# A change to a kernel

A Trainium2 kernel in Tile for eight cores. Each change is traced through the code before it is run; then its result is given, and at the end why.

## The inputs

From the reference program:

~~~python
D_MODEL = 1024
BATCH = 1
SEQ = 512
DEPTH = 2
EPS = 1e-6
D_FF = 2816
RET_HEADS = 4
RET_DK = 128
RET_DV = 256
RET_QK = RET_HEADS * RET_DK
RET_V = RET_HEADS * RET_DV
RET_CHUNK = 128
ROPE_BASE = 10000.0
DIL_CONFIGS = ((128, 1), (512, 4), (2048, 16))
DIL_HEADS_PER_GROUP = 4
DIL_HEADS = DIL_HEADS_PER_GROUP * len(DIL_CONFIGS)
DIL_DH = 128
DIL_WIDTH = DIL_HEADS * DIL_DH
DIL_OUT = DIL_HEADS_PER_GROUP * DIL_DH
N_BUCKETS = 32
MAX_DISTANCE = 1024
NEG = -1e30
IN_SIZES = (RET_QK, RET_QK, RET_V, RET_V, DIL_WIDTH, DIL_WIDTH, DIL_WIDTH, D_MODEL, D_MODEL)
IN_WIDTH = sum(IN_SIZES)
IN_SPLITS = tuple(int(s) for s in np.cumsum(IN_SIZES)[:-1])
kernel_name = "hybrid_retention_dilated_macaron_encoder"
_drawn_inputs = setup_float32
def setup_float32(seed: int = 0) -> dict:
    key = jax.random.key(0)
    ks = jax.random.split(key, 24)
    f32 = jnp.float32
    nrm = lambda k, shape, fan_in: jax.random.normal(k, shape, f32) * (fan_in ** -0.5)
    gain = lambda k, shape: 1.0 + 0.02 * jax.random.normal(k, shape, f32)
    decay_exp = (5.0 + jnp.arange(RET_HEADS, dtype=f32))[None, None, :] + \
        0.25 * jax.random.uniform(ks[9], (DEPTH, 2, RET_HEADS), f32)
    return {
        "x": jax.random.normal(ks[0], (BATCH, SEQ, D_MODEL), f32),
        "rel_bias": 0.2 * jax.random.normal(ks[1], (N_BUCKETS, DIL_HEADS), f32),
        "norm_ffn1": gain(ks[2], (DEPTH, D_MODEL)),
        "ffn1_gate": nrm(ks[3], (DEPTH, D_MODEL, D_FF), D_MODEL),
        "ffn1_up": nrm(ks[4], (DEPTH, D_MODEL, D_FF), D_MODEL),
        "ffn1_down": nrm(ks[5], (DEPTH, D_FF, D_MODEL), D_FF),
        "norm_mix": gain(ks[6], (DEPTH, D_MODEL)),
        "w_in": nrm(ks[7], (DEPTH, D_MODEL, IN_WIDTH), D_MODEL),
        "b_gate": 0.02 * jax.random.normal(ks[8], (DEPTH, 2 * D_MODEL), f32),
        "ret_decay_exp": decay_exp,
        "ret_norm": gain(ks[10], (DEPTH, RET_V)),
        "w_ret_o": nrm(ks[11], (DEPTH, RET_V, D_MODEL), RET_V),
        "dil_q_norm": gain(ks[12], (DEPTH, DIL_DH)),
        "dil_k_norm": gain(ks[13], (DEPTH, DIL_DH)),
        "w_dil_o": nrm(ks[14], (DEPTH, DIL_OUT, D_MODEL), DIL_OUT),
        "w_out": nrm(ks[15], (DEPTH, D_MODEL, D_MODEL), D_MODEL),
        "norm_ffn2": gain(ks[16], (DEPTH, D_MODEL)),
        "ffn2_gate": nrm(ks[17], (DEPTH, D_MODEL, D_FF), D_MODEL),
        "ffn2_up": nrm(ks[18], (DEPTH, D_MODEL, D_FF), D_MODEL),
        "ffn2_down": nrm(ks[19], (DEPTH, D_FF, D_MODEL), D_FF),
    }
def setup_float32(seed=0):
    import zlib
    import numpy as np
    out = dict(_drawn_inputs(seed))
    spreads = {}
    factors = {'rel_bias': 3.463,
     'norm_ffn1': 3.932,
     'norm_mix': 2.862,
     'b_gate': 8.0,
     'ret_norm': 6.281,
     'dil_q_norm': 8.0,
     'dil_k_norm': 8.0,
     'norm_ffn2': 5.128}
    for name, (base, spread) in spreads.items():
        noise = np.random.default_rng([zlib.crc32(name.encode()), seed]).standard_normal(out[name].shape)
        drawn = base * np.exp(spread * noise) if base else spread * noise
        out[name] = __import__('jax').numpy.asarray(drawn.astype(out[name].dtype))
    for name, factor in factors.items():
        out[name] = (out[name] * factor).astype(out[name].dtype)
    return out
def setup_inputs():
    return {k: jnp.asarray(v).astype(jnp.bfloat16) for k, v in setup_float32(0).items()}
~~~

## The kernel

This version passes the check below. Parts that the changes do not touch are left out, as marked.

~~~python
import functools
import math
import numpy as np
import ml_dtypes
import concourse.bass as bass
from concourse.replica_groups import get_hbm_peer
from concourse import mybir
BF = mybir.dt.bfloat16
HF = mybir.dt.float16
F32 = mybir.dt.float32
AF = mybir.ActivationFunctionType
OP = mybir.AluOpType
# ... lines 13 to 17 left out
FAST = 24
L = 2
FT = [(0, 128), (128, 128), (256, 96)]
# ... lines 21 to 34 left out
def _t5_bucket(rel):
    nb, max_exact = 16, 8
    ret = np.where(rel > 0, nb, 0)
# ... lines 38 to 42 left out
def _consts():
# ... lines 44 to 60 left out
    rot = np.zeros((128, 128), np.float32)
# ... lines 62 to 70 left out
    eye = np.eye(128, dtype=np.float32)
    return dict(hot=hot.astype(bf), cs=cs, rot=rot.astype(np.float16), delta=delta.reshape(2, 128, 1024).astype(np.float16), eye32=eye, eyeh=eye.astype(np.float16), eye=eye.astype(bf), flip=eye[::-1].astype(bf))
def kernel(tc, ins, outs):
    nc = tc.nc
    V, S, T, G, SP = nc.vector, nc.scalar, nc.tensor, nc.gpsimd, nc.sync
    E = mybir.EngineType
    S.preload_act_table_set("natural_log_exp_and_others")
    C = {k: nc.inline_tensor(v, name="c_" + k) for k, v in _consts().items()}
# ... lines 79 to 87 left out
    with ExitStack() as es:
        def pool(name, bufs=1, space=None):
            kw = {} if space is None else {"space": space}
            return es.enter_context(tc.tile_pool(name=name, bufs=bufs, **kw))
        cp = pool("const")
        wp = pool("w")
        ap1 = pool("act1")
        ap2 = pool("act2", 2)
        ap3 = pool("act3", 3)
        dr = pool("dram", 1, DRAM)
        pm = pool("pm", 6, PSUM)
        pd_ = pool("pd", 2, PSUM)
        def mm(name, shape=(128, 512)):
            return pm.tile(list(shape), F32, name=name, tag="mm")
        def mm2(name):
            return pd_.tile([128, 512], F32, name=name, tag="m2")
        es.enter_context(tc.manual_schedule(engines={E.PE, E.Activation, E.DVE, E.SP}))
        STT = []
        for hf in range(2):
# ... lines 107 to 125 left out
        class Exchange:
# ... lines 127 to 129 left out
            def send(self, out, in_, pat="R p f -> S p R f", acquire=None):
# ... lines 131 to 133 left out
                self.cc.wait_inc(sem, inc, acquire=[out if acquire is None else acquire])
            def scatter(self, out, in_):
                sem = self.cc.sems[self.i]
                self.i += 1
                inc = self.cc.remote_dma_broadcast_einops(out, in_, remote_sem=sem, rearrange="R P S F -> S P R F")
                self.cc.wait_inc(sem, inc, acquire=[out])
            def pair(self, sends, acquire):
                sem = self.cc.sems[self.i]
                self.i += 1
                n = len(sends(0))
                for arm in tc.SwitchCoreId([E.Pool]):
                    peer = get_hbm_peer(arm.pa)
                    for there, here in sends(arm.logical % 2):
# ... lines 147 to 154 stand in the diff
        xt = [ap1.tile([128, 1024], BF, name=f"xt{r}", tag=["eg", "OQK", "PT", "QK"][r]) for r in range(4)]
        def load_x(rs):
            for r in rs:
                SP.dma_start(out=xt[r][:], in_=xr[r])
        load_x((0, 1))
        xc = ap1.tile([128, 4, 128], BF, name="xc", tag="OBR")
        G.dma_start(out=xc[:], in_=ins["x"][0].rearrange("(i r) d -> i r d", r=4)[:, :, bass.ds(gpid * 128, 128)])
        gn = cp.tile([128, 32], F32, name="gn")
        gnb = cp.tile([128, 32], BF, name="gnb")
        GC = {}
        V.memset(gnb[:], 0.0)
        def ld(key, src, n):
            c = ld.c
            for l in range(L):
                GC[key, l] = c + l * (n // L)
            G.dma_start(out=gnb[:, c:c + n], in_=src)
            ld.c += n
        ld.c = 0
        for nm in ("norm_mix", "norm_ffn2", "norm_ffn1"):
# ... lines 174 to 180 left out
        for l in range(L):
            GC["b", l] = ld.c
            G.dma_start(out=gnb[:, ld.c:ld.c + 2], in_=ins["b_gate"].rearrange("l (d c p) -> l c p d", d=2, c=8)[l, bass.ds(gpid, 1)].squeeze(0))
            ld.c += 2
        de = cp.tile([128, 4], BF, name="de")
        G.dma_start(out=de[:].rearrange("p (l d) -> p l d", l=2), in_=ins["ret_decay_exp"][:, :, bass.ds(gh, 1)].squeeze(2).partition_broadcast(128))
        dl = ap1.tile([128, 1024], HF, name="dl")
        G.dma_start(out=dl[:], in_=C["delta"][bass.ds(gj, 1), :, :].squeeze(0))
        rbl = cp.tile([35, 3], BF, name="rbl")
        G.dma_start(out=rbl[:], in_=C["eye"][93:128, 125:128])
        hot = ap1.tile([35, 1785], BF, name="hot", tag="EG")
        G.dma_start(out=hot[:], in_=C["hot"][bass.ds(gj, 1), :, :].squeeze(0))
        G.dma_start(out=rbl[0:32, :], in_=ins["rel_bias"].rearrange("b (g h) -> b g h", h=4)[:, :, bass.ds(gh, 1)].squeeze(2))
        cs = cp.tile([128, 2, 512], HF, name="cs")
        G.dma_start(out=cs[:], in_=C["cs"][:, :, :])
        cso = cp.tile([128, 2, 256], HF, name="cso")
        for qb in range(2):
            G.dma_start(out=cso[:, :, 128 * qb:128 * qb + 128], in_=C["cs"][:, :, bass.ds(gj * 128 + 256 * qb, 128)])
        def gcol(nm, l, d=0):
            c = GC[nm, l] + d
            return gn[:, c:c + 1]
# ... lines 202 to 213 stand in the diff
            wg = wp.tile([128, 8, 352], BF, name=f"wg{w}_{l}", tag=f"wg{w}")
            wu = wp.tile([128, 8, 352], BF, name=f"wu{w}_{l}", tag=f"wu{w}")
            last = (l, w) == (L - 1, 2)
            wd = wp.tile([128, 8, 3, 128] if last else [128, 3, 1024], BF, name=f"wd{w}_{l}", tag=f"wd{w}")
            gs = ins[f"ffn{w}_gate"][l].rearrange("(k p) f -> p k f", p=128)
            us = ins[f"ffn{w}_up"][l].rearrange("(k p) f -> p k f", p=128)
            n = 2 if (l, w) == (0, 1) else 4
            n = 2
# ... lines 222 to 231 stand in the diff
                ds = ds[:, bass.ds(spid * 128, 128)].rearrange("(r f) d -> f r d", r=8) if last else ds[bass.ds(spid * 352, 352), :]
            def downs():
                for m, (o, n) in enumerate(FT):
                    if last:
                        for r in range(0, 8, 4):
                            wload(wd[0:n, r:r + 4, m, :], ds[o:o + n, r:r + 4])
                    else:
# ... lines 239 to 243 left out
        def load_mix(l, after=None):
            wm = wp.tile([128, 8, WMC], BF, name=f"wm_{l}", tag="wm")
            ws = ins["w_in"][l].rearrange("(k p) c -> p k c", p=128)
            todo = []
            def ld(dst, n, src):
                if l == 0:
                    todo.append(lambda: wload(wm[:, :, dst:dst + n], ws[:, :, bass.ds(src, n)]))
# ... lines 251 to 256 left out
                if dst == CA:
                    for one in queue[-2:]:
                        tc.add_manual_dep(one, after.name, mybir.DependencyInfo(mybir.DependencyClass.Sync, mybir.DependencyReason.DATA), reason="the first mixer's exchanges go first")
# ... lines 260 to 273 left out
            def rest():
                for k in range(0, 8, 4):
                    wload(wro[:, k:k + 4], ins["w_ret_o"][l].rearrange("(k p) c -> p k c", p=128)[:, k:k + 4])
                wload(wdo[:], ins["w_dil_o"][l].rearrange("(k p) c -> p k c", p=128))
                for k in range(0, 8, 4):
                    wload(wo[:, k:k + 4], ins["w_out"][l].rearrange("(k p) c -> p k c", p=128)[:, k:k + 4])
            if l == 0:
                todo.append(rest)
                def more(n, after=None):
                    n0 = len(queue)
                    for _ in range(min(n, len(todo))):
                        todo.pop(0)()
                    if after is not None:
                        tc.add_manual_dep(queue[n0], after.name, mybir.DependencyInfo(mybir.DependencyClass.Sync, mybir.DependencyReason.DATA), reason="an exchange goes first")
# ... lines 288 to 291 left out
        wf1 = load_ffn(0, 1)
        wmix, more = load_mix(0)
# ... lines 294 to 301 left out
        of32 = cp.tile([128, 128], F32, name="of32")
        V.memset(of32[:], 1.0)
        eight = cp.tile([128, 1], F32, name="eight")
        V.memset(eight[:], -math.log(8.0))
        m32 = cp.tile([128, 1], HF, name="m32")
        V.memset(m32[:], 1.0 / 128)
        o128 = cp.tile([128, 128], BF, name="o128")
        V.memset(o128[:], 1.0 / 128)
        o256 = cp.tile([128, 128], BF, name="o256")
        V.memset(o256[:], 1.0 / 256)
        place = cp.tile([128, 4], BF, name="place")
        S.activation(place[:, bass.ds(aj, 1)], epst[:], AF.Copy)
        V.memset(place[:, bass.ds(vj + 2, 1)], 0.0)
        XN = newXN()
        fb = ap1.tile([3, 1785], BF, name="fb", tag="eg")
        gp = dr.tile([3, 1785], BF, name="gp")
        def bias_rows(i):
            w = min(510, 1785 - 510 * i)
            pb = mm(f"pb{i}")
            T.matmul(pb[0:3, 0:w], lhsT=rbl[:], rhs=hot[:, 510 * i:510 * i + w], start=True, stop=True)
            S.activation(fb[:, 510 * i:510 * i + w], pb[0:3, 0:w], AF.Copy)
        lc0 = cp.tile([128, 4], F32, name="lc0")
# ... lines 324 to 330 stand in the diff
                if h:
                    S.activation(junk[:], xh, AF.Square, accum_out=ss0[:, 4 + r:5 + r])
# ... lines 333 to 370 stand in the diff
        bt0 = cp.tile([128, 2, 512], BF, name="bt0")
        bt12 = cp.tile([128, 256], BF, name="bt12")
        DT = [cp.tile([128, 4, 256], BF, name=f"DT{l}") for l in range(L)]
        def setup_xres():
            ptt = mm("ptr").bitcast(BF)[:, 0:512].rearrange("p (a b) -> p a b", a=4)
            for r in range(4):
                T.transpose(ptt[:, r, :], xc[:, r, :], eye[:])
            V.tensor_copy(xres[:], ptt.rearrange("p a b -> p (a b)"))
        def setup_small():
            V.tensor_copy(gn[:], gnb[:])
            c0 = GC["dil_q_norm", 0]
            k0 = GC["dil_k_norm", 0]
            V.scalar_tensor_tensor(gn[:, c0:c0 + 2], gn[:, c0:c0 + 2], 128 ** -0.5, gn[:, k0:k0 + 2], OP.mult, OP.mult)
            c0 = GC["b", 0]
            V.tensor_scalar(gn[:, c0:c0 + 4], gn[:, c0:c0 + 4], -1.0, None, OP.mult)
            S.activation(lg[:], de[:], AF.Exp, scale=-math.log(2.0))
            S.activation(lg[:], lg[:], AF.Ln, bias=onet[:], scale=-1.0)
            V.tensor_scalar(lgn[:], lg[:], -1.0, None, OP.mult)
# ... lines 389 to 397 left out
        def setup_decay(l, c):
# ... lines 399 to 404 left out
            S.activation(DT[l][:, c, :], t1[:], AF.Exp, bias=kst[:])
        cnt = [0]
        def uid():
            cnt[0] += 1
            return cnt[0]
        def warm(ps, n):
            for _ in range(n):
                T.matmul(ps, lhsT=o128[:], rhs=bt12[:], start=True, stop=True, skip_group_check=True)
        def sigmoid(dst, src, scale=-1.0, mid=None, mid2=None):
            S.activation(dst, src, AF.Exp, scale=scale)
            if mid is not None:
                mid()
            S.activation(dst, dst, AF.Ln, bias=onet[0:dst.shape[0], :])
            if mid2 is not None:
                mid2()
# ... lines 420 to 435 stand in the diff
            q = scale.q[0:n, 256 * hf:256 * hf + 256]
            V.tensor_tensor(z, g[0:n, 0:256], q, OP.mult)
            if mid0 is not None:
                mid0()
            e = ap2.tile([128, 256], F32, name="e")
            sigmoid(e[0:n, :], z, scale=-8.0, mid=mid1, mid2=mid2)
            (G if zq is None else zq).tensor_tensor(w, z, q, OP.mult)
            H = ap1.tile([128, 256], HF, name=f"H{uid()}", tag=f"H{hf}{m}")
            p = ap2.tile([128, 256], F32, name="p")
            def prod():
                eng.tensor_tensor(p[0:n, :], e[0:n, :], w, OP.mult)
            def finish():
                V.tensor_tensor(H[0:n, :], p[0:n, :], u[0:n, 0:256], OP.mult)
            return H, prod, finish
        spare = []
        class Scale:
            def __init__(self):
# ... lines 453 to 473 stand in the diff
                self.new = Scale()
                self.sq = {}
                self.warm = 0
                self.mixer = False
                self.late0 = self.late1 = lambda: None
            def send(self, hf):
                c = slice(256 * hf, 256 * hf + 256)
                pl = ap1.tile([128, 256], HF, name=f"pl{uid()}", tag=f"pl{hf}")
                one = V.scalar_tensor_tensor(pl[:], xres[:, c], self.gain, self.prev.R[:, c], OP.mult, OP.mult).ins
                self.ex.send(self.XNn[:, hf], pl[:])
                return one
            def send_block(self, hf, b):
                c = slice(256 * hf + 128 * b, 256 * hf + 128 * b + 128)
                pl = ap1.tile([128, 128], HF, name=f"pl{uid()}", tag=f"plb{b}")
                V.scalar_tensor_tensor(pl[:], xres[:, c], self.gain, self.prev.R[:, c], OP.mult, OP.mult)
                self.ex.send(self.XNn[:, hf, :, 128 * b:128 * b + 128], pl[:])
            def square(self, hf):
                sq = self.sq[hf] = ap2.tile([128, 256], BF, name="nsq")
                return S.activation(sq[:], xres[:, 256 * hf:256 * hf + 256], AF.Square).ins
            def stats(self, hf, n=0):
                st = mm("st")
                warm(st[:, 0:256], n)
                T.matmul(st[:, 0:256], lhsT=o1[:], rhs=self.sq[hf][:], start=True, stop=True)
                row = ap1.tile([1, 256], BF, name="row")
                S.activation(row[:], st[0:1, 0:256], AF.Copy)
                self.ex.send(STT[hf][0:8, :], row[:], "R p f -> S (R p) f", acquire=STT[hf][:])
            def apply0(self, hf):
                c = slice(256 * hf, 256 * hf + 256)
                rp = mm("rp")
                T.matmul(rp[:, 0:256], lhsT=o1[:], rhs=STT[hf][:], start=True, stop=True)
                S.activation(self.new.L[:, c], rp[:, 0:256], AF.Ln, bias=epst[:], scale=1.0 / 1024)
            def apply1(self, hf):
                c = slice(256 * hf, 256 * hf + 256)
                V.tensor_tensor(self.new.q[:, c], self.new.L[:, c], self.prev.L[:, c], OP.subtract)
            def apply2(self, hf, eighth=False, R=True):
                c = slice(256 * hf, 256 * hf + 256)
                S.activation(self.new.q[:, c], self.new.q[:, c], AF.Exp, scale=-0.5, **(dict(bias=eight[:]) if eighth else {}))
                if R:
                    S.activation(self.new.R[:, c], self.new.L[:, c], AF.Exp, scale=-0.5)
            def apply(self, hf, eighth=False, R=True):
                self.apply0(hf)
                self.apply1(hf)
                self.apply2(hf, eighth, R)
        def ffn(XN, w, gain, XNn, before, first=False, FA=None, extra={}):
            wg, wu, wd = w
            def gate(gu, m, hf, mid=None):
                o, n = FT[m]
                for k in range(8):
                    if k == 4 and mid is not None:
                        mid()
                    T.matmul(gu[0:n, 0:256], lhsT=wg[:, k, o:o + n], rhs=XN[:, hf, k, :], start=k == 0, stop=k == 7)
            def up(u, m, hf):
                o, n = FT[m]
                for k in range(8):
# ... lines 528 to 544 stand in the diff
                    gate(g, m, hf, mid)
                    u = mm("uu")
# ... lines 547 to 553 stand in the diff
                dt_ = [None, None]
                def down(hf, ms):
                    if dt_[hf] is None:
                        dt_[hf] = [mm("dt") for _ in range(4)]
                    for m in ms:
                        o, n = FT[m]
                        for d in range(8):
                            ps = dt_[hf][d // 2][:, 256 * (d % 2):256 * (d % 2) + 256]
                            T.matmul(ps, lhsT=wd[0:n, m, 128 * d:128 * d + 128], rhs=Hs[hf][m][0:n, :], start=m == 0 and d % 2 == 0, stop=m == 2, skip_group_check=True)
                def parts(hf):
                    DS[hf] = ap1.tile([128, 8, 256], HF, name=f"DS{uid()}", tag="DS")
                    for i in range(4):
                        dst = DS[hf][:, 2 * i:2 * i + 2, :].rearrange("p a b -> p (a b)")
                        if i % 2:
                            last = V.tensor_copy(dst, dt_[hf][i][:]).ins
                        else:
                            S.activation(dst, dt_[hf][i][:], AF.Copy)
                    ex.scatter(RA[hf][:], DS[hf][:])
                    return last
                def arrive0(hf, between=()):
                    ra = RA[hf]
                    for i, n in enumerate((4, 2, 1)):
                        V.tensor_tensor(ra[:, 0:n, :], ra[:, 0:n, :], ra[:, n:2 * n, :], OP.add)
                        if i < len(between):
                            between[i]()
                    xs = xres[:, 256 * hf:256 * hf + 256]
                    V.scalar_tensor_tensor(xs, ra[:, 0, :], 32.0, xs, OP.mult, OP.add)
                    nx_[0].square(hf)
                def arrive1(hf):
                    return nx_[0].send(hf)
                def half(hf, gu, norm, late0, late1, stats):
                    p0, f0 = start(hf, 0, gu)
# ... lines 586 to 588 left out
                    gu = mms(hf, 1)
                    p1, f1 = start(hf, 1, gu)
                    if norm.mixer:
                        f0()
                        p1()
                        late1()
                        gu = mms(hf, 2)
                        p2, f2 = start(hf, 2, gu)
                    else:
                        p1()
                        gu = mms(hf, 2)
                        late0()
                        p2, f2 = start(hf, 2, gu, mid2=stats)
                        f0()
                        late1()
                    down(hf, (0,))
                    f1()
                    p2()
                    f2()
# ... lines 608 to 644 stand in the diff
                else:
                    g = mm2("gg")
                    if FA is not None:
                        warm(g[:, 0:256], before.warm - 2)
                        turn_x(0)()
                    else:
                        warm(g[:, 0:256], before.warm)
                    gu = mms(0, 0, g, lambda: before.apply(0, True, FA is None))
                    if FA is not None:
                        return last_part(wd, before, FA, mms, start, Hs, gu)
                    half(0, gu, before, before.late0, before.late1, (lambda: None) if before.mixer else lambda: before.stats(1))
                    nx = nx_[0] = Norm(ex, gain, XNn, before.new)
                    down(0, (1, 2))
                    parts(0)
                    half(1, mms(1, 0, None, lambda: before.apply(1, True)), nx, lambda: arrive0(0), lambda: arrive1(0), lambda: nx.stats(0))
                    down(1, (1, 2))
                    parts(1)
                nx.late0, nx.late1 = lambda: arrive0(1), lambda: arrive1(1)
                if first:
# ... lines 664 to 669 left out
        def last_part(wd, before, FA, mms, start, Hs, gu):
# ... lines 671 to 675 left out
            def down(hf, b, ms):
                dps[hf, b] = mm("dps")
                for m in ms:
                    o, n = FT[m]
                    for r in range(8):
                        T.matmul(dps[hf, b][:, 0:128], lhsT=HA[hf][m][0:n, r, 128 * b:128 * b + 128], rhs=wd[0:n, r, m, :], start=m == 0 and r == 0, stop=m == 2 and r == 7, skip_group_check=True)
# ... lines 682 to 687 left out
            p0, f0 = start(0, 0, gu)
            p0()
            before.late0()
            gu = mms(0, 1)
            before.late1()
            pt1 = turn_x(1)
            p1, f1 = start(0, 1, gu)
# ... lines 695 to 697 left out
            gu = mms(0, 2)
            before.apply0(1)
            p2, f2 = start(0, 2, gu, lambda: before.apply1(1), lambda: before.apply2(1, True, False))
# ... lines 701 to 706 left out
            q1, g1 = start(1, 1, mms(1, 1))
# ... lines 708 to 725 left out
                xt_[0] = ap1.tile([128, 512], F32, name="xt", tag="DS")
# ... lines 727 to 732 left out
        def mix(l, XN, w, gain, XNn, before):
            wm, wro, wdo, wo = w
            if True:
# ... lines 736 to 793 left out
                nx = Norm(ex, gain, XNn, before.new)
# ... lines 795 to 827 left out
                RK = ap1.tile([128, 512], HF, name="RK")
                K0 = ap1.tile([128, 512], HF, name="K0")
                RQ = ap1.tile([128, 256], HF, name="RQ")
                OQK = ap1.tile([128, 5, 256], HF, name="OQK")
                QK = ap1.tile([128, 5, 256], HF, name="QK")
                RQ0 = ap1.tile([128, 256], HF, name="RQ0")
                t1 = ap1.tile([128, 512], HF, name="rt1")
                t2 = ap1.tile([128, 512], HF, name="rt2")
# ... lines 836 to 882 left out
                eg = ap1.tile([128, 512], F32, name="eg", tag="sq1")
# ... lines 884 to 897 left out
                PT = ap1.tile([128, 4, 256], BF, name="PT")
# ... lines 899 to 911 left out
                ro = mm("ro")
# ... lines 913 to 916 left out
                for qb in range(2):
# ... lines 918 to 920 left out
                    for g in range(2):
                        T.matmul(s12[:, b + 128 * g:b + 128 * g + 128], lhsT=QK[:, 1 + g, qs], rhs=QK[:, 3 + g, qs], start=False, stop=True, skip_group_check=True)
                s0 = [mm("s0"), mm2("s0")]
                nmp = ap2.tile([128, 2], F32, name="nmp")
                nms = [None, None]
                def s0_mm(qb):
                    qs = slice(128 * qb, 128 * qb + 128)
                    T.matmul(s0[qb][:], lhsT=flip[:], rhs=bt0[:, qb, :], start=True, stop=False, skip_group_check=True)
                    T.matmul(s0[qb][:], lhsT=QK[:, 0, qs], rhs=K0[:], start=False, stop=True, skip_group_check=True)
                def s0_(qb):
                    nms[qb] = ap2.tile([128, 1], F32, name="nm")
                    V.tensor_reduce(nms[qb][:], s0[qb][:], AX.X, OP.max, negate=True)
                    V.tensor_tensor(nms[qb][:], nms[qb][:], nmp[:, qb:qb + 1], OP.min)
                V.tensor_reduce(nmp[:, 0:1], s12[:, 0:256], AX.X, OP.max, negate=True)
                def ve_out(b):
                    V.tensor_scalar(VE[:, bass.ds(vj, 1), b, :].squeeze(1), pvs[b][:, 0:192], qc[:, b:b + 1], None, OP.mult)
                s0_mm(0)
                s0_(0)
                ve_out(2)
                ro_(0)
# ... lines 941 to 949 stand in the diff
                OBD = ap1.tile([128, 256], HF, name="OBD")
                V12 = ap1.tile([128, 2, 2, 128], HF, name="V12")
                V0 = ap1.tile([128, 4, 128], HF, name="V0")
                OBR = ap1.tile([128, 2, 2, 128], HF, name="OBR")
                prs, dgs, dens = [None] * 2, [None] * 2, [None] * 2
                def soft(qb, between=None):
                    pr = ap2.tile([128, 768], HF, name="pr")
                    den = ap2.tile([128, 2], F32, name="den")
                    S.activation(pr[:, 0:512], s0[qb][:], AF.Exp, bias=nms[qb][:], accum_out=den[:, 0:1])
                    if between is not None:
                        between()
                    S.activation(pr[:, 512:768], s12[:, 256 * qb:256 * qb + 256], AF.Exp, bias=nms[qb][:], accum_out=den[:, 1:2])
                    prs[qb], dens[qb] = pr, den
                def soft2(qb):
# ... lines 964 to 966 left out
                    dgs[qb] = ap2.tile([128, 128], HF, name="dgh")
                    V.tensor_scalar(dgs[qb][:], eyeh[:], den[:, 0:1], None, OP.mult)
                def ret(qb):
                    V.tensor_tensor(OBR[:, qb], eg[:].rearrange("p (d b i) -> p d b i", d=2, b=2)[:, :, qb, :], rr[:, 128 * qb:128 * qb + 128].unsqueeze(1).to_broadcast([128, 2, 128]), OP.mult)
                    ex.send(OAR[qb][:].rearrange("p a b c -> p a (b c)"), OBR[:, qb].rearrange("p b c -> p (b c)"))
                def pv_(qb):
# ... lines 973 to 975 left out
                    return ptp, ap2.tile([128, 6, 128], HF, name="pts")
                def pv_out(pp, c, eng):
                    put(pp[1][:, 3 * c:3 * c + 3, :].rearrange("p a b -> p (a b)"), pp[0][c][:, 0:384], eng)
                def ov_(qb, pts):
# ... lines 980 to 984 left out
                    for i in range(6):
                        lv = V0[:, i, :] if i < 4 else V12[:, i - 4, qb, :]
                        T.matmul(ov[:, 0:128], lhsT=lv, rhs=pts[:, i, :], start=i == 0, stop=i == 5)
                    V.tensor_copy(OBD[:, 128 * qb:128 * qb + 128], ov[:, 0:128])
                    ex.send(OAD[qb][:], OBD[:, 128 * qb:128 * qb + 128])
                s0_mm(1)
                pg[1] = mm("pg")
                gate_mms = [functools.partial(T.matmul, pg[1][:, 256 * i:256 * i + 256], lhsT=wm[:, k, c:c + 128], rhs=XN[:, 1, k, :], start=k == 0, stop=k == 7, skip_group_check=True) for i, c in enumerate((CGA, CGB)) for k in range(8)]
                def more_gates(n):
                    for _ in range(n):
                        gate_mms.pop(0)()
                more_gates(5)
                def ret_square():
                    S.activation(rsq[:], ro[:], AF.Square)
                    for d in range(2):
                        T.matmul(ms[:, 0:256], lhsT=o256[:], rhs=rsq[:, 256 * d:256 * d + 256], start=d == 0, stop=d == 1)
                    more_gates(7)
                def ret_scale():
# ... lines 1003 to 1008 stand in the diff
                soft2(0)
                ret(0)
                V.tensor_reduce(nmp[:, 1:2], s12[:, 256:512], AX.X, OP.max, negate=True)
                s0_(1)
                pts0 = pv_(0)
                pv_out(pts0, 0, S)
                pv_out(pts0, 1, S)
                soft(1)
                ov_(0, pts0[1])
                pyr = [mm2("pyr"), mm2("pyr")]
                pyd = [None, None]
                tms = [None, None]
                def py_ret(jj):
                    for k in range(8):
                        T.matmul(pyr[jj][:, 0:256], lhsT=wro[:, k, :], rhs=OAR[jj][:, 2 * (k // 2):2 * (k // 2) + 2, k % 2, :], start=k == 0, stop=k == 7)
                def py_dil(jj):
                    if jj == 0:
                        pyd[0] = [mm("pyd"), mm("pyd")]
# ... lines 1027 to 1058 left out
                def out(jj):
                    n = 256 // len(MA[jj])
                    for b, M in enumerate(MA[jj]):
                        pw = mm("pw")
                        warm(pw[:, 0:256], 2 if (jj, b) == (0, 0) else 0)
                        for k in range(8):
                            T.matmul(pw[:, 0:n], lhsT=wo[:, k, :], rhs=M[:, k, :], start=k == 0, stop=k == 7)
                        xs = xres[:, 256 * jj + n * b:256 * jj + n * b + n]
                        V.tensor_tensor(xs, xs, pw[:, 0:n], OP.add)
                        if jj == 0:
                            nx.send_block(0, b)
                def late0():
                    out(1)
                    nx.send(1)
                    nx.square(1)
                out(0)
                nx.square(0)
                py_ret(1)
                nx.stats(0)
                py_dil(1)
                gated_ret(1)
                merge(1)
                nx.late0, nx.late1 = late0, lambda: nx.stats(1)
                nx.warm = 8
                nx.mixer = True
                return nx
# ... lines 1085 to 1091 stand in the diff
            nx = mix(l, XM, wmix, gcol("norm_ffn2", l), X2, nx)
            if l + 1 < L:
                spare.extend(functools.partial(setup_decay, l + 1, c) for c in range(4))
                n0 = len(queue)
                downs()
                wf1 = load_ffn(l + 1, 1)
                for one in queue[n0:n0 + 2]:
                    tc.add_manual_dep(one, nx.mark.name, mybir.DependencyInfo(mybir.DependencyClass.Sync, mybir.DependencyReason.DATA), reason="the first mixer's exchanges go first")
                wmix = load_mix(l + 1, nx.mark)
                XN = newXN()
                nx = ffn(X2, wf2, gcol("norm_ffn1", l + 1), XN, nx)
                wf2, downs = load_ffn(l + 1, 2)
            else:
                n0 = len(queue)
                downs()
                for one in queue[n0:n0 + 2]:
                    tc.add_manual_dep(one, nx.mark.name, mybir.DependencyInfo(mybir.DependencyClass.Sync, mybir.DependencyReason.DATA), reason="the mixer's exchanges go first")
                FX = newXN()
                FA = [FX.bitcast(BF)[:, hf].rearrange("p r f -> p (r f)")[:, 1024 * b:1024 * b + 1024].rearrange("p (r f) -> p r f", r=8) for hf in range(2) for b in range(2)]
                ffn(X2, wf2, None, None, nx, FA=FA)
~~~

## The check

Each version is built for the chip and then run in the instruction-level simulator with its race detector on. The run must end, and the outputs must be finite and agree with the reference within bounds. A version can fail by a data race, a semaphore race, a deadlock, NaN or inf, wrong values, a read of memory that it has not written, or a refusal by the build. The simulator fills memory that was never written with NaN and refuses most reads of bytes that still belong to an earlier tile. Tile gives a tile its slot at its first write; tiles of one tag take their slots in the order in which the code first writes them, while other ready work may be reordered; a deadlock over slots is found when the kernel is built.

## Change 1, to the kernel above

~~~diff
--- before.py
+++ after.py
@@ -147,8 +147,8 @@
                         self.cc.remote_dma(there, here, remote_sem=sem, pid=peer.peer_pid, routing_id=peer.peer_routing_id, dma_engine_mask=peer.peer_dma_mask)
                 self.cc.wait_inc(sem, 16 * n, acquire=acquire)
         ex = Exchange([a[:] for a in STT + XNs + RA + OAR + OAD + MA[0] + MA[1] + [ZK, ZC, ZAB, ZD, VE, RV]], 64)
-        eyeh = cp.tile([128, 128], HF, name="eyeh")
-        S.dma_start(out=eyeh[:], in_=C["eyeh"][:, :])
+        eye = cp.tile([128, 128], BF, name="eye")
+        S.dma_start(out=eye[:], in_=C["eye"][:, :])
         g8 = ap1.tile([8, 128], BF, name="g8", tag="sq1")
         S.dma_start(out=g8[:], in_=ins["norm_ffn1"][0].rearrange("(k p) -> k p", p=128))
         xr = ins["x"][0].rearrange("(i r) d -> r i d", r=4)
@@ -202,12 +202,12 @@
         queue = []
         def wload(out, in_):
             one = SP.dma_start(out=out, in_=in_)
-            ahead = 3 if len(queue) < FAST else 2
+            ahead = 4 if len(queue) < 8 else 3 if len(queue) < FAST else 2
             if len(queue) >= ahead:
                 tc.add_manual_dep(one.ins, queue[-ahead].name, mybir.DependencyInfo(mybir.DependencyClass.Sync, mybir.DependencyReason.DATA), reason="few weight loads in flight")
             queue.append(one.ins)
         eye32 = cp.tile([128, 128], F32, name="eye32")
-        eye = cp.tile([128, 128], BF, name="eye")
+        eyeh = cp.tile([128, 128], HF, name="eyeh")
         flip = cp.tile([128, 128], BF, name="flip")
         roth = cp.tile([128, 128], HF, name="rot")
         def load_ffn(l, w):
@@ -222,10 +222,10 @@
             for h in range(0, 8, n):
                 wload(wg[:, h:h + n, :], gs[:, h:h + n, :])
                 wload(wu[:, h:h + n, :], us[:, h:h + n, :])
-                if (l, w, h) == (0, 1, 0):
-                    load_x((2, 3))
+                if (l, w) == (0, 1) and h in (2, 4):
+                    load_x((1 + h // 2,))
             if (l, w) == (0, 1):
-                for t_, c in ((eye32, "eye32"), (eye, "eye"), (roth, "rot"), (flip, "flip")):
+                for t_, c in ((eye32, "eye32"), (eyeh, "eyeh"), (roth, "rot"), (flip, "flip")):
                     SP.dma_start(out=t_[:], in_=C[c][:, :])
             ds = ins[f"ffn{w}_down"][l]
             if w == 2:
@@ -324,7 +324,6 @@
         ss0 = cp.tile([128, 8], F32, name="ss0")
         g1 = cp.tile([128, 8], F32, name="g1")
         def norm0(r):
-            rs = ap2.tile([128, 1], F32, name="ss")
             for h, tag in enumerate(("DS", "sq0")):
                 junk = ap1.tile([128, 512], BF, name="junk", tag=tag)
                 xh = xt[r][:, 512 * h:512 * h + 512]
@@ -333,38 +332,29 @@
                 else:
                     V.scalar_tensor_tensor(junk[:], xh, 1.0, xh, OP.mult, OP.mult, accum_out=ss0[:, r:r + 1])
             V.tensor_scalar(ss0[:, r:r + 1], ss0[:, r:r + 1], 1.0 / 1024, EPS, OP.mult, OP.add)
-            return ss0[:, 4 + r:5 + r], rs
-        def diag0(r, ss, rs):
-            S.activation(lc0[:, r:r + 1], ss, AF.Ln, bias=ss0[:, r:r + 1], scale=1.0 / 1024)
-            S.activation(rs[:], lc0[:, r:r + 1], AF.Exp, scale=-0.5)
-            dg = ap2.tile([128, 128], HF, name="dgh")
-            V.tensor_scalar(dg[:], eyeh[:], rs[:], None, OP.mult)
-            return dg
-        def turn0(hf, dgs, pts):
+            S.activation(lc0[:, r:r + 1], ss0[:, 4 + r:5 + r], AF.Ln, bias=ss0[:, r:r + 1], scale=1.0 / 1024)
+        XB = XN.bitcast(BF)
+        def turn0(hf, pts):
             for b in range(2):
                 for k in range(8):
-                    T.matmul(pts[k // 2][:, 256 * (k % 2) + 128 * b:256 * (k % 2) + 128 * b + 128], lhsT=xt[2 * hf + b][:, 128 * k:128 * k + 128], rhs=dgs[b][:], start=True, stop=True, skip_group_check=True)
+                    T.matmul(pts[k // 2][:, 256 * (k % 2) + 128 * b:256 * (k % 2) + 128 * b + 128], lhsT=xt[2 * hf + b][:, 128 * k:128 * k + 128], rhs=eye[:], start=True, stop=True, skip_group_check=True)
             for i in range(4):
                 if i % 2:
-                    V.tensor_tensor(XN[:, hf, 2 * i:2 * i + 2, :], pts[i].rearrange("p (k i) -> p k i", k=2), g1[:, 2 * i:2 * i + 2].unsqueeze(2).to_broadcast([128, 2, 256]), OP.mult)
+                    V.tensor_tensor(XB[:, hf, 2 * i:2 * i + 2, :], pts[i].rearrange("p (k i) -> p k i", k=2), g1[:, 2 * i:2 * i + 2].unsqueeze(2).to_broadcast([128, 2, 256]), OP.mult)
                 else:
                     for k in range(2):
-                        S.activation(XN[:, hf, 2 * i + k, :], pts[i][:, 256 * k:256 * k + 256], AF.Copy, scale=g1[:, 2 * i + k:2 * i + k + 1])
-        pts = [mm("ptx") for _ in range(4)]
+                        S.activation(XB[:, hf, 2 * i + k, :], pts[i][:, 256 * k:256 * k + 256], AF.Copy, scale=g1[:, 2 * i + k:2 * i + k + 1])
         gus = [mm("gu") for _ in range(3)]
+        pts = [mm2("ptx"), mm2("ptx"), mm("ptx"), mm("ptx")]
         def warm0(n):
             for _ in range(n):
                 T.matmul(pts[3][:, 0:128], lhsT=o128[:], rhs=o1[:], start=True, stop=True, skip_group_check=True)
-        warm0(39)
-        T.matmul(gus[1][:, 0:8], lhsT=g8[:], rhs=eyeh[0:8, 0:8], start=True, stop=True, skip_group_check=True)
-        n0, n1 = norm0(0), norm0(1)
-        d0 = diag0(0, *n0)
-        d1 = diag0(1, *n1)
+        warm0(17)
+        T.matmul(gus[1][:, 0:8], lhsT=g8[:], rhs=eye[0:8, 0:8], start=True, stop=True, skip_group_check=True)
         V.tensor_copy(g1[:], gus[1][:, 0:8])
-        turn0(0, [d0, d1], pts)
-        n2 = norm0(2)
-        n3 = norm0(3)
-        dgs1 = [diag0(2, *n2), diag0(3, *n3)]
+        turn0(0, pts)
+        for r in range(4):
+            norm0(r)
         xres = cp.tile([128, 512], F32, name="xres")
         lg = cp.tile([128, 4], F32, name="lg")
         lgn = cp.tile([128, 4], F32, name="lgn")
@@ -420,16 +410,6 @@
             S.activation(dst, dst, AF.Exp, scale=-1.0)
         def both(q):
             return q.unsqueeze(1).to_broadcast([q.shape[0], 2, 256])
-        def hidden(gu, n, hf, m):
-            e = ap2.tile([128, 256], F32, name="e")
-            sigmoid(e[0:n, :], gu[0:n, 0:256])
-            H = ap1.tile([128, 256], HF, name=f"H{uid()}", tag=f"H{hf}{m}")
-            p = ap2.tile([128, 256], F32, name="p")
-            def prod():
-                V.tensor_tensor(p[0:n, :], e[0:n, :], gu[0:n, 0:256], OP.mult)
-            def finish():
-                V.scalar_tensor_tensor(H[0:n, :], p[0:n, :], 1.0 / 64, gu[0:n, 256:512], OP.mult, OP.mult)
-            return H, prod, finish
         def hidden2(g, u, n, hf, scale, m, eng, zq=None, mid0=None, mid1=None, mid2=None):
             z2 = ap2.tile([128, 512], F32, name="z")
             z, w = z2[0:n, 0:256], z2[0:n, 256:512]
@@ -453,21 +433,19 @@
                 self.L = ap2.tile([128, 512], F32, name="L")
                 self.R = ap2.tile([128, 512], F32, name="R")
                 self.q = ap2.tile([128, 512], F32, name="q")
-        def scale0():
-            dgs = []
-            for r in range(4):
-                dg = ap1.tile([128, 128], F32, name=f"dg{r}", tag=["PT", "rt1", "K0", "RK"][r])
-                V.tensor_scalar(dg[:], eye32[:], lc0[:, r:r + 1], None, OP.mult)
-                dgs.append(dg)
-            return dgs
-        def scale1(dgs):
-            sc0 = Scale()
-            lp = mm("lp")
-            for r in range(4):
-                T.matmul(lp[:, 128 * r:128 * r + 128], lhsT=of32[:], rhs=dgs[r][:], start=True, stop=True)
-            V.tensor_copy(sc0.L[:], lp[:])
-            S.activation(sc0.R[:], sc0.L[:], AF.Exp, scale=-0.5)
-            return sc0
+        class Scale0(Scale):
+            def first(self):
+                lp = self.lp = mm("lp")
+                for r in range(4):
+                    dg = ap1.tile([128, 128], F32, name=f"dg{r}", tag=["rt2", "rt1", "K0", "RK"][r])
+                    V.tensor_scalar(dg[:], eye[:], lc0[:, r:r + 1], None, OP.mult)
+                    T.matmul(lp[:, 128 * r:128 * r + 128], lhsT=of32[:], rhs=dg[:], start=True, stop=True, skip_group_check=True)
+                for hf in range(2):
+                    c = slice(256 * hf, 256 * hf + 256)
+                    S.activation(self.q[:, c], lp[:, c], AF.Exp, scale=-0.5, bias=eight[:])
+            def rest(self):
+                V.tensor_copy(self.L[:], self.lp[:])
+                S.activation(self.R[:], self.L[:], AF.Exp, scale=-0.5)
         class Norm:
             def __init__(self, ex, gain, XNn, prev):
                 self.ex, self.gain, self.XNn, self.prev = ex, gain, XNn, prev
@@ -528,17 +506,7 @@
                     T.matmul(u, lhsT=wu[:, k, o:o + n], rhs=XN[:, hf, k, :], start=k == 0, stop=k == 7)
             if True:
                 Hs = [[None] * 3, [None] * 3]
-                sc = before.new if before else None
-                def mms1(hf, m):
-                    gu = mm("gu")
-                    gate(gu, m, hf)
-                    up(gu[0:FT[m][1], 256:512], m, hf)
-                    return gu
-                def start1(hf, m, gu):
-                    Hs[hf][m], prod, fin = hidden(gu, FT[m][1], hf, m)
-                    if (hf, m) in extra:
-                        extra[hf, m]()
-                    return prod, fin
+                sc = before.new if before else Scale0()
                 def mms(hf, m, g=None, mid=None):
                     if g is None:
                         g = mm2("gg")
@@ -547,7 +515,7 @@
                     up(u[0:FT[m][1], 0:256], m, hf)
                     return g, u
                 def start(hf, m, gu, mid0=None, mid1=None, mid2=None):
-                    Hs[hf][m], prod, fin = hidden2(*gu, FT[m][1], hf, sc, m, V if m == 2 or FA is not None else G, None if FA is None else V, mid0, mid1, mid2)
+                    Hs[hf][m], prod, fin = hidden2(*gu, FT[m][1], hf, sc, m, V if m == 2 or FA is not None or (first and hf == 0) else G, V if first and hf == 0 else None if FA is None else V, mid0, mid1, mid2)
                     return prod, fin
                 nx_ = [None]
                 DS = [None, None]
@@ -608,37 +576,43 @@
                     if spare:
                         spare.pop(0)()
                 if first:
-                    nx = nx_[0] = Norm(ex, gain, XNn, None)
+                    nx = nx_[0] = Norm(ex, gain, XNn, sc)
                     for k in range(8):
                         for m, (o, n) in enumerate(FT):
                             T.matmul(gus[m][0:n, 0:256], lhsT=wg[:, k, o:o + n], rhs=XN[:, 0, k, :], start=k == 0, stop=k == 7, skip_group_check=True)
                             T.matmul(gus[m][0:n, 256:512], lhsT=wu[:, k, o:o + n], rhs=XN[:, 0, k, :], start=False, stop=k == 7, skip_group_check=True)
-                        if k == 3:
-                            turn0(1, dgs1, [mm2("ptx"), mm2("ptx"), mm("ptx"), mm("ptx")])
-                            dgs = scale0()
-                    pf = [start1(0, m, gus[m]) for m in range(3)]
-                    for p, f in pf:
-                        p()
-                        f()
-                    gu = mms1(1, 0)
-                    down(0, (0, 1, 2))
-                    pf = start1(1, 0, gu)
-                    more(2, parts(0))
-                    pf[0]()
-                    pf[1]()
-                    nx.prev = scale1(dgs)
-                    setup_xres()
-                    gu = mms1(1, 1)
-                    p1, f1 = start1(1, 1, gu)
-                    gu = mms1(1, 2)
-                    arrive0(0)
+                        if k == 5:
+                            turn0(1, [mm2("ptx"), mm2("ptx"), mm("ptx"), mm("ptx")])
+                            sc.first()
+                    p0, f0 = start(0, 0, (gus[0], gus[0][:, 256:512]))
+                    p1, f1 = start(0, 1, (gus[1], gus[1][:, 256:512]))
+                    p0()
+                    f0()
+                    p2, f2 = start(0, 2, (gus[2], gus[2][:, 256:512]))
                     p1()
-                    p2, f2 = start1(1, 2, gu)
-                    more(1, arrive1(0))
                     f1()
                     p2()
                     f2()
+                    gu = mms(1, 0)
+                    p0, f0 = start(1, 0, gu)
+                    setup_small()
+                    gu = mms(1, 1)
+                    p0()
+                    p1, f1 = start(1, 1, gu)
+                    down(0, (0, 1, 2))
+                    more(2, parts(0))
+                    f0()
+                    p1()
+                    f1()
+                    sc.rest()
+                    setup_xres()
+                    gu = mms(1, 2)
+                    arrive0(0)
+                    p2, f2 = start(1, 2, gu)
+                    more(1, arrive1(0))
                     down(1, (0,))
+                    p2()
+                    f2()
                     nx.stats(0)
                     down(1, (1, 2))
                     more(99, parts(1))
@@ -941,9 +915,6 @@
                 ve_out(3)
                 ex.pair(lambda j: [(VE[:, j].rearrange("p a b -> p (a b)"), VE[:, j].rearrange("p a b -> p (a b)"))], [VE[:]])
                 ro_(1)
-                for d in range(2):
-                    c = slice(256 * d, 256 * d + 256)
-                    V.scalar_tensor_tensor(eg[:, c], ro[:, c], gcol("ret", l, d), eg[:, c], OP.mult, OP.mult)
                 rsq = ap1.tile([128, 512], BF, name="rsq")
                 rr = ap1.tile([128, 256], F32, name="rr")
                 ms = mm("ms")
@@ -1003,6 +974,9 @@
                     S.activation(rr[:], ms[:, 0:256], AF.Ln, bias=epst[:])
                     S.activation(rr[:], rr[:], AF.Exp, scale=-0.5)
                 soft(0, ret_square)
+                for d in range(2):
+                    c = slice(256 * d, 256 * d + 256)
+                    V.scalar_tensor_tensor(eg[:, c], ro[:, c], gcol("ret", l, d), eg[:, c], OP.mult, OP.mult)
                 ret_scale()
                 G.tensor_copy(V0[:].rearrange("p b (j d) -> p j b d", j=2), VE[:, :, :, 0:64])
                 G.tensor_copy(V12[:], VE[:, :, :, 64:192].rearrange("p g (h b) d -> p g h b d", h=2)[:, :, :, bass.ds(gj, 1), :].squeeze(3))
@@ -1085,7 +1059,7 @@
         nx = None
         for l in range(L):
             XM = newXN()
-            nx = ffn(XN, wf1, gcol("norm_mix", l), XM, nx, first=l == 0, extra={} if l else {(1, 0): setup_small})
+            nx = ffn(XN if l else XB, wf1, gcol("norm_mix", l), XM, nx, first=l == 0)
             if l == 0:
                 wf2, downs = load_ffn(0, 2)
             X2 = newXN()
~~~

### Trace

1. The diff, hunk by hunk.
- `eye` (BF) now loads first on the Activation queue, and `eyeh` (HF) moves to the later SP loop.
- `wload` allows 4 weight loads in flight for the first 8. `load_x` for rows 2 and 3 moves to h = 2 and h = 4.
- `norm0` absorbs the Ln and writes `lc0`. `diag0` goes, and `turn0` multiplies by plain `eye` and writes `XB`, a BF view of `XN`.
- `pts` takes two `mm2` and two `mm` tiles. `warm0` falls from 39 to 17.
- `hidden`, `mms1` and `start1` go. `Scale0` has `first` (an `mm` tile `lp`, four `dg` tiles, `q`) and `rest` (`L`, `R`).
- `start` sends some products to V when `first and hf == 0`.
- The `first` branch of `ffn` is reordered around `gus`, `mms`, `down`, `parts` and `sc.rest`.
- In `mix`, the two `eg` products move behind `soft(0, ret_square)`.
- The call of `ffn` takes `XB` for l = 0 and drops `extra`.

2. Identities. `eye` is written by `S.dma_start(out=eye[:], ...)` before `T.matmul(gus[1][:, 0:8], lhsT=g8[:], rhs=eye[0:8, 0:8]...)`. `eyeh` is written by the SP loop, and its printed reader is `V.tensor_scalar(dgs[qb][:], eyeh[:], ...)` in the mixer. Both have a writer under the right name. The matmul is now BF by BF. Closed.

3. Loads. At h = 2, `1 + h // 2` is 2, and at h = 4 it is 3. With `n = 2`, h takes 0, 2, 4, 6, so both rows are loaded once. For queue length 4 the dependency names `queue[-4]`, which exists. Closed.

4. Does dropping the norm from `turn0` lose a factor? `XB` holds x times g1. `lc0` is the Ln of the mean square plus EPS. `first` spreads it by `of32` and diagonal `dg` tiles, then `q = exp(-0.5 L - ln 8)`, one eighth of the rms scale. In `hidden2`, z = g·q, the sigmoid uses scale -8, w = z·q, and H = sigmoid·w·u. That carries two factors of 1/8, the 1/64 of the removed `hidden`. Each of gate and up gets one rms scale. The values agree.

5. Legality. `V.tensor_scalar(dg[:], eye[:], lc0[:, r:r + 1], ...)` has one BF SBUF tensor and an fp32 pointer scalar. `V.tensor_tensor(z, g[0:n, 0:256], q, ...)` has one PSUM input, within the limit the Trainium skill gives on its PSUM page. Products on G read `e` and `w`, both in SBUF. `XN.bitcast(BF)` keeps the element size. Closed.

6. PSUM slots of tag `mm` before the first ffn. The pool is `pool("pm", 6, PSUM)`: six slots, one bank each. First writes run `pts[3]` (by `warm0`), `gus[1]`, `pts[2]`, then at k = 0 `gus[0]` and `gus[2]`. That is five. At k = 5 `turn0(1, ...)` takes two more `mm` tiles. The first fills slot six; the second waits for an old `ptx`, which the first `turn0` has finished reading. `lp` takes the next slot, freed by the other old `ptx`. Live now: three `gus`, two `ptx`, `lp`: six. It fits here.

7. First half of the hidden work. `start(0, m, ...)` reads `gus[m]`; `f0`, `f1` and `f2` read the up columns. All three `f` calls come before `mms(1, 0)`, so every `gus` can be released without help from later PE work. The second `ptx` pair is read by the copies of `turn0(1)`, also earlier. What stays live is `lp`, because its last reader is `V.tensor_copy(self.L[:], self.lp[:])` in `rest`.

8. Second half, up to `down`. `gu = mms(1, 0)` takes an `mm2` for g and `u = mm("uu")`. `gu = mms(1, 1)` takes another `mm2` and another `uu`. The two `mm2` slots are free of `ptx`. Tag `mm` now holds `lp`, `uu` of (1,0) and `uu` of (1,1): three.

The reader of a `uu` tile is only `finish`: `V.tensor_tensor(H[0:n, :], p[0:n, :], u[0:n, 0:256], OP.mult)`. Neither `start` nor `p0()` reads it. In the new code `f0()` and `f1()` stand after `more(2, parts(0))`.

9. `down(0, (0, 1, 2))`. `dt_[hf] = [mm("dt") for _ in range(4)]` asks for four more. For m = 0, d = 0 and 1 write `dt[0]` (slot four), d = 2 and 3 write `dt[1]` (slot five), d = 4 and 5 write `dt[2]` (slot six). At d = 6 `dt[3]` has its first write and needs a seventh.

Which of the six can be released before that write?
- `dt[0]`, `dt[1]`, `dt[2]`: still accumulating for m = 1 and 2, whose matmuls stand behind d = 6 on PE. Their readers are in `parts(0)`.
- `lp`: released by `sc.rest()`, on V after `parts(0)`.
- `uu` of (1,0) and (1,1): released by `f0()` and `f1()`, on V after `parts(0)`.

10. Could V run `f0`, `f1` or `rest` ahead of `parts(0)`? The kernel enters `tc.manual_schedule(engines={E.PE, E.Activation, E.DVE, E.SP})`, so the written order appears to hold on DVE and PE. The V part of `parts(0)` is `last = V.tensor_copy(dst, dt_[hf][i][:]).ins` for i = 1 and 3. The copy at i = 3 reads `dt[3]`, so it waits for the very matmul that has no slot; the copy at i = 1 also waits for m = 2, behind it on PE. So PE waits for a release by V, and V stands at a copy that waits for PE. The cycle is closed.

11. Is the count right against the steady code? In `half`, `f0()` precedes `down(hf, (0,))`, leaving two `uu` tiles and four `dt` tiles: six, exactly the pool. The old first branch held one `gu` at `down(0, ...)`, and `lp` was made only after `parts(0)`. The new branch holds two `uu` tiles with `lp` as well, so seven against six is a real excess. Omitted lines could only add holders.

12. Remaining places. The `dg` tags `rt2`, `rt1`, `K0`, `RK` are used again only later. `eg` is read by `ret(0)`, which stands after the moved products. `setup_small` now runs between `mms(1, 0)` and `mms(1, 1)`; it cannot free the three held tiles. None of these fails earlier in the printed lines.

13. Weighing. Values, dtypes and load order hold. The deciding fault is the demand for a seventh `mm` bank at m = 0, d = 6 of `down(0, ...)`, with every release behind `parts(0)` on DVE. It does not depend on timing while the written order binds PE and DVE. The forecast is a slot deadlock, found when the kernel is built.

Verdict before the run: it deadlocks (chance of passing: 5 in 100).

### Result

The version deadlocked.

~~~text
concourse.bass_interp.DeadlockException: Deadlock detected!
Tile dt_521 (needed by I-528, InstMatmult from kernel.py::530) is waiting for a slot of tag 'mm' of pool 'pm' (bufs=6); all of that tag's slots are held by dt_518, dt_519, dt_520, lp_397, uu_466, uu_499.
If the tiles on a line above must be live at the same time, raise bufs= for their tag or give some of them another tag.
Core 0, ins I-529, InstMatmult from kernel.py::530 deadlocked waiting for instruction I-528, InstMatmult from kernel.py::530 to start in instruction I-529
Core 0, ins I-530, InstMatmult from kernel.py::530 deadlocked waiting for instruction I-529, InstMatmult from kernel.py::530 to start in instruction I-530
Core 0, ins I-536, InstMatmult from kernel.py::530 deadlocked waiting for instruction I-528, InstMatmult from kernels/tile_own_2
~~~

## Trying a fix

Steps 8 to 10 found this fault. `dt_521` is the fourth `dt`; the six slots are held by `dt_518` to `dt_520`, `lp_397`, `uu_466` and `uu_499`. One release ahead of `down` would do; `f0()` can supply it, since `p0()` already stands earlier. The tail is cut.

~~~diff
--- before.py
+++ after.py
@@ -600,7 +600,7 @@
                     p0()
                     p1, f1 = start(1, 1, gu)
+                    f0()
                     down(0, (0, 1, 2))
                     more(2, parts(0))
-                    f0()
                     p1()
                     f1()
~~~

`f0()` now reads `uu` of (1,0) on DVE before the copies of `parts(0)`, so its slot can go to the fourth `dt`. Live are `lp`, one `uu` and four `dt`: six of six. `f0()` needs only `p0()`, written earlier. At the later `down(1, (0,))`, `lp` and the older `uu` tiles are free, so four `dt`, one `uu` and `st` fit. The risk left is a fault in omitted lines; it weighs little. Chance of passing: 86 in 100.

The patched version passed the check.

The run fits the count of six, `lp` included: one release ahead of `down` is enough. The patch cures the fault. On DVE the copies of `parts(0)` now stand behind `f0()`. By the printed lines `sc.rest()` ahead of `down` would free `lp` instead; that order was not run. "needs only `p0()`" is false: `f0()` also reads `u`, which `mms(1, 0)` has written.

## Why change 1 failed

A tile holds its slot of a tag until its last access, so when all slots of the tag are held, a new tile of that tag can be written only if some holder's last access does not wait for that write, through its data or through the order of an engine. The check's statement on slots, the Tile page's release of each tile, which depends on all its accessors, and the kernel's `bufs` and `manual_schedule` give this rule. Before the change, the first `down` met one live `gu` and four `dt` tiles, and `scale1` took `lp` after `parts(0)`.

On a chip. The build stops while the instructions are being ordered, so no program exists and nothing reaches a chip.

The trace in hindsight. The forecast was right, and by the true cause: steps 8 to 10 decided it, and the message confirms them holder for holder.

Step 5 is incomplete in "Products on G read `e` and `w`": in the second half `w` itself is made on G from `z` and `q`, which also lie in SBUF, so its conclusion stands. Step 13 is too broad in "every release behind `parts(0)` on DVE": the `dt` tiles are released by the copies inside `parts(0)`, and those of `dt[0]` and `dt[2]` are on Activation. The cycle is the same, since those copies too wait for matmuls behind d = 6 on PE.

Step 10 left open whether DVE might run `f0` or `rest` early ("appears to hold"). The result fits the written order, and moving only `f0()` ahead of `down` made the patched version pass. The patched version passed with the call of `setup_small` in place. No second fault showed.

To carry over. When a rewrite keeps a tile alive across a later phase, count that tag's live tiles at each first write against `bufs`. Where the count would exceed it, check that at least one holder's last access can complete without waiting for that write, either through its data or through the written order of its engine.
